# A change to a kernel

A Trainium2 kernel in raw Bass. Each change is traced through the code before it is run; then its result is given, and at the end why.

## The inputs

From the reference program:

~~~python
D_MODEL = 1024
BATCH = 1
SEQ = 2048
DEPTH = 1
DEC_BATCH = 8
DEC_SEQ = 8
PAST_LEN = 8192
PAGE_SIZE = 128
HEAD_DIM = 64
H_A = 8
Q_LORA = 384
KV_LORA = 256
QK_NOPE = 64
QK_ROPE = 32
V_HEAD = 64
H_B = 4
DILATED_PATTERNS = ((128, 1), (512, 4), (2048, 16))
WIN_MAX = 2048
ROT_DIM = HEAD_DIM // 4
H_C = 4
N_MEM = 256
MIX_A = H_A * V_HEAD
MIX_B = H_B * HEAD_DIM
MIX_C = H_C * HEAD_DIM
MIX_WIDTH = MIX_A + MIX_B + MIX_C
ROPE_THETA = 500000.0
EPS = 1e-6
Q_BLOCK = 128
ATT_SCALE = HEAD_DIM ** -0.5
MLA_SCALE = (QK_NOPE + QK_ROPE) ** -0.5
PROJ_SIZES = (Q_LORA, KV_LORA, QK_ROPE, MIX_B, MIX_B, MIX_B, MIX_C, MIX_WIDTH)
D_PROJ = sum(PROJ_SIZES)
SPLIT_POINTS = tuple(int(c) for c in np.cumsum(PROJ_SIZES)[:-1])
kernel_name = 'hymba_mla_dilated_memxattn_decode_step'
_drawn_inputs = setup_inputs
def setup_inputs(seed: int = 0) -> dict:
    key = jax.random.key(seed)
    ks = jax.random.split(key, 21)
    n_pages = PAST_LEN // PAGE_SIZE
    n_used = DEC_BATCH * n_pages
    n_pool = n_used + n_used // 4
    buf_len = min(WIN_MAX, PAST_LEN)
    def normal(k, shape, scale=1.0):
        return jax.random.normal(k, shape, jnp.float32) * scale
    def gain(k, n):
        return 1.0 + normal(k, (DEPTH, n), 0.01)
    page_table = jax.random.permutation(ks[5], n_pool)[:n_used].reshape(DEC_BATCH, n_pages).astype(jnp.int32)
    return {
        'x_prompt': normal(ks[0], (BATCH, SEQ, D_MODEL)),
        'x_sample': normal(ks[1], (DEC_BATCH, DEC_SEQ, D_MODEL)),
        'mem_prompt': normal(ks[2], (BATCH, N_MEM, D_MODEL)),
        'cache_ckv': normal(ks[3], (DEPTH, n_pool, PAGE_SIZE, KV_LORA)),
        'cache_krope': normal(ks[4], (DEPTH, n_pool, PAGE_SIZE, QK_ROPE)),
        'page_table': page_table,
        'cache_win_k': normal(ks[6], (DEPTH, DEC_BATCH, buf_len, H_B, HEAD_DIM)),
        'cache_win_v': normal(ks[7], (DEPTH, DEC_BATCH, buf_len, H_B, HEAD_DIM)),
        'cache_mem_k': normal(ks[8], (DEPTH, DEC_BATCH, N_MEM, H_C, HEAD_DIM)),
        'cache_mem_v': normal(ks[9], (DEPTH, DEC_BATCH, N_MEM, H_C, HEAD_DIM)),
        'norm_in': gain(ks[10], D_MODEL),
        'w_in': normal(ks[11], (DEPTH, D_MODEL, D_PROJ), D_MODEL ** -0.5),
        'q_a_norm': gain(ks[12], Q_LORA),
        'w_uq': normal(ks[13], (DEPTH, Q_LORA, H_A, QK_NOPE + QK_ROPE), Q_LORA ** -0.5),
        'kv_a_norm': gain(ks[14], KV_LORA),
        'w_uk': normal(ks[15], (DEPTH, KV_LORA, H_A, QK_NOPE), KV_LORA ** -0.5),
        'w_uv': normal(ks[16], (DEPTH, KV_LORA, H_A, V_HEAD), KV_LORA ** -0.5),
        'mem_norm': gain(ks[17], D_MODEL),
        'w_mem_kv': normal(ks[18], (DEPTH, D_MODEL, 2 * MIX_C), D_MODEL ** -0.5),
        'w_out': normal(ks[19], (DEPTH, MIX_WIDTH, D_MODEL), MIX_WIDTH ** -0.5),
        'norm_final': 1.0 + normal(ks[20], (D_MODEL,), 0.01),
    }
def setup_inputs(seed=0):
    import zlib
    import numpy as np
    out = dict(_drawn_inputs(seed))
    spreads = {}
    factors = {'cache_ckv': 7.248,
     'cache_krope': 8.0,
     'norm_in': 5.728,
     'q_a_norm': 8.0,
     'kv_a_norm': 5.792,
     'mem_norm': 5.769,
     'norm_final': 5.872}
    for name, (base, spread) in spreads.items():
        noise = np.random.default_rng([zlib.crc32(name.encode()), seed]).standard_normal(out[name].shape)
        drawn = base * np.exp(spread * noise) if base else spread * noise
        out[name] = jnp.asarray(drawn.astype(out[name].dtype))
    for name, factor in factors.items():
        out[name] = (out[name] * factor).astype(out[name].dtype)
    return out
~~~

## The kernel

This version passes the check below. Parts that the changes do not touch are left out, as marked.

~~~python
from contextlib import ExitStack
import numpy as np
import concourse.bass as bass
from concourse import mybir
F32 = mybir.dt.float32
F32R = mybir.dt.float32r
I32 = mybir.dt.int32
ALU = mybir.AluOpType
ACT = mybir.ActivationFunctionType
AXX = mybir.AxisListType.X
P = 128
D = 1024
DK = D // P
SEQ = 2048
NT_PROMPT = SEQ // P
DEC_B, DEC_T = 8, 8
NS = DEC_B * DEC_T
NT = NT_PROMPT + 1
TOK = NT * P
H_A, NOPE, ROPE, VH = 8, 64, 32, 64
QL, KVL = 384, 256
H_B, H_C, HD = 4, 4, 64
ROT = HD // 4
NMEM = 256
MIX_A = H_A * VH
# ... lines 26 to 32 left out
CHUNKS = [(0, QL + ROPE), (QL + ROPE, KVL + 256), (QL + ROPE + KVL + 256, 512), (QL + ROPE + KVL + 256 + 512, 256)]
W_COLS = sum(n for _, n in CHUNKS)
NC = len(CHUNKS)
# ... lines 36 to 40 left out
    def sb(self, name, shape, dt=F32):
        return self.stack.enter_context(self.nc.sbuf_tensor(f"{self.prefix}_{name}", shape, dt, side=self.side))
    def ps(self, name, shape):
        return self.stack.enter_context(self.nc.psum_tensor(f"{self.prefix}_{name}", shape, F32))
    def sem(self, name):
        self.sems.append(self.nc.alloc_semaphore(f"{self.prefix}_{name}"))
        return self.sems[-1]
# ... lines 48 to 51 left out
def mm3(pe, out, lhs, rhs, start, stop):
    (lh, ll), (rh, rl) = lhs, rhs
    pe.matmul(out, lh, rh, start=start, stop=False)
    pe.matmul(out, lh, rl, start=False, stop=False)
    return pe.matmul(out, ll, rh, start=False, stop=stop)
def input_projection(nc, io, in_rms, mkT, mv):
    RAW = 3
    with ExitStack() as stack:
        b = Buffers(nc, stack, "proj")
        w_hi = b.sb("w_hi", [P, DK, W_COLS], F32R)
        w_lo = b.sb("w_lo", [P, DK, W_COLS], F32R)
        w_raw = b.sb("w_raw", [P, RAW, W_COLS])
        gain = b.sb("gain", [P, DK])
        kv_gain = b.sb("kv_gain", [P, KVL])
        q_gain = b.sb("q_gain", [P, QL])
        ident = b.sb("ident", [P, P])
        x_raw = b.sb("x_raw", [P, 2, DK, P])
        x_hi = b.sb("x_hi", [P, 2, DK, P], F32R)
        x_lo = b.sb("x_lo", [P, 2, DK, P], F32R)
        rows = b.sb("rows", [P, 2, D])
        rot = b.sb("rot", [P, 2, 48])
        junk = b.sb("junk", [P, QL + KVL])
        ss, v, sq, r = (b.sb(n, [P, 2, 3]) for n in ("ss", "v", "sq", "r"))
        rv = b.sb("rv", [P, 1])
        cq = b.sb("cq", [P, 2, QL])
# ... lines 77 to 89 left out
        mem_w = w_raw[:].rearrange("p r c -> p (r c)")[:, 0:DK * 512].rearrange("p (k c) -> p k c", c=512)
        mem_kv = mem_rows[:, :, 0:512]
        mem_ss, mem_v, mem_sq, mem_r = (b.sb(n, [P, MT]) for n in ("mem_ss", "mem_v", "mem_sq", "mem_r"))
        acc = b.ps("acc", [P, NC, 512])
        tr = b.ps("tr", [P, 2, 4, P])
        mem_acc = b.ps("mem_acc", [P, MT, 512])
        mem_loaded, mem_gained, mem_squared, mem_mean, mem_root, mem_inverse, mem_projected, mem_kept, mem_turned, mem_stored = (
# ... lines 97 to 103 stand in the diff
        proj_done, stats_done, v_done, sq_done, r_done = (
            b.sem(n) for n in ("proj_done", "stats_done", "v_done", "sq_done", "r_done"))
        act_evac, dve_evac, staging_free, rope_done = (
            b.sem(n) for n in ("act_evac", "dve_evac", "staging_free", "rope_done"))
        tr_done, tr_evac, featT_free, stored, featT_stored, chain = (
            b.sem(n) for n in ("tr_done", "tr_evac", "featT_free", "stored", "featT_stored", "chain"))
        CHAIN = 9
# ... lines 111 to 120 stand in the diff
                sp.dma_start(x_raw[:, u, :, :], io["xT"].rearrange("(k p) t -> p k t", p=P)[:, :, bass.ds(n * P, P)]).then_inc(x_loaded[u], 16)
# ... lines 122 to 132 stand in the diff
                t = bass.ds(n * P, P)
                sp.dma_start(io["ckv_out"][t, :], ckv[:, u, :]).then_inc(stored, 16)
                sp.dma_start(io["kr_out"][t, :], kr[:, u, :]).then_inc(stored, 16)
# ... lines 136 to 138 left out
                sp.sem_inc(staging_free, 1)
            sp.sem_inc(staging_free, 2)
            load(1, 0, 1)
            sp.wait_ge(w_low, DK)
# ... lines 143 to 146 left out
            with sp.Fori(1, NT_PROMPT // 2) as i:
                for u in range(2):
                    load(i * 2 + u, i, u)
                    store(i * 2 + u - 2, u)
            load(NT_PROMPT, NT_PROMPT // 2, 0)
            for n in range(NT_PROMPT - 2, NT):
# ... lines 153 to 158 left out
        def _(pool):
            def store(n, u):
# ... lines 161 to 170 left out
                pool.sem_inc(featT_free, 3)
            pool.sem_inc(featT_free, 3)
            with pool.Fori(0, NT_PROMPT // 2) as i:
                for u in range(2):
                    store(i * 2 + u, u)
            store(NT_PROMPT, 0)
        @block.scalar
# ... lines 178 to 184 stand in the diff
                act.activation(x_hi[:, u, :, :], x_raw[:, u, :, :], ACT.Copy).then_inc(x_high, 1)
            def tile(n, k, u, last=False):
                act.wait_ge(rows_loaded[u], k * 16 + 16)
                act.activation(rows[:, u, :], rows[:, u, :], ACT.Square, accum_out=ss[:, u, 0:1]).then_inc(rows_used, 1)
                act.wait_ge(proj_done, n * NC + 2 * NC + 1)
                act.activation(junk[:, 0:QL], acc[:, 0, 0:QL], ACT.Square, accum_out=ss[:, u, 1:2])
                act.wait_ge(proj_done, n * NC + 2 * NC + 2)
                act.activation(junk[:, QL:], acc[:, 1, 0:KVL], ACT.Square, accum_out=ss[:, u, 2:3]).then_inc(stats_done, 1)
                act.wait_ge(v_done, n + 1)
                act.activation(sq[:, u, 0:1], v[:, u, 0:1], ACT.Sqrt)
                act.activation(sq[:, u, 1:2], v[:, u, 1:2], ACT.Sqrt)
                act.activation(sq[:, u, 2:3], v[:, u, 2:3], ACT.Sqrt).then_inc(sq_done, 1)
                if not last:
                    split(n + 1, k if u == 0 else k + 1, 1 - u)
                act.wait_ge(r_done, n + 1)
                act.wait_ge(staging_free, n + 1)
                act.wait_ge(dve_evac, n * 2 + 3)
                act.activation(kr_in[:, u, :], acc[:, 0, QL:QL + ROPE], ACT.Copy, scale=r[:, u, 0:1]).then_inc(act_evac, 1)
                act.wait_ge(dve_evac, n * 2 + 4)
                act.activation(qkb[:, u, 0:H_B, :], acc[:, 1, KVL:].rearrange("p (h d) -> p h d", d=HD), ACT.Copy, scale=r[:, u, 0:1]).then_inc(act_evac, 1)
                act.wait_ge(proj_done, n * NC + 2 * NC + 3)
                act.activation(qkb[:, u, H_B:, :], acc[:, 2, 0:256].rearrange("p (h d) -> p h d", d=HD), ACT.Copy, scale=r[:, u, 0:1])
# ... lines 207 to 216 stand in the diff
            tile(NT_PROMPT, NT_PROMPT // 2, 0, last=True)
            act.wait_ge(mem_loaded, 64)
            for t in range(MT):
# ... lines 220 to 223 left out
            for t in range(MT):
                act.wait_ge(mem_projected, t + 1)
                act.activation(mem_kv[:, t, :], mem_acc[:, t, :], ACT.Copy, scale=mem_r[:, t:t + 1]).then_inc(mem_kept, 1)
            act.wait_ge(mem_kept, MT)
            act.activation(mv[:], mem_kv[:, :, 256:512], ACT.Copy).then_inc(mem_kept, 1)
        @block.vector
        def _(dve):
            dve.sem_inc(x_low, 2)
            dve.sem_inc(rope_done, 2)
            dve.sem_inc(dve_evac, 2)
            dve.sem_inc(tr_evac, 2)
            def split(n, u):
                dve.wait_ge(x_high, n + 1)
                dve.tensor_tensor(x_lo[:, u, :, :], x_raw[:, u, :, :], x_hi[:, u, :, :].bitcast(F32), ALU.subtract).then_inc(x_low, 1)
            def tile(n, u, last=False):
# ... lines 239 to 246 left out
                link(dve.tensor_scalar(v[:, u, 1:2], ss[:, u, 1:2], rv[:, 0:1], 1.0 / QL, ALU.mult, ALU.mult))
                link(dve.tensor_scalar(v[:, u, 2:3], ss[:, u, 2:3], rv[:, 0:1], 1.0 / KVL, ALU.mult, ALU.mult))
                dve.tensor_scalar(v[:, u, 1:3], v[:, u, 1:3], EPS, None, ALU.add).then_inc(v_done, 1)
                if not last:
                    split(n + 1, 1 - u)
# ... lines 252 to 256 left out
                dve.scalar_tensor_tensor(cq[:, u, :], acc[:, 0, 0:QL], r[:, u, 1:2], q_gain[:], ALU.mult, ALU.mult).then_inc(dve_evac, 1)
                dve.scalar_tensor_tensor(ckv[:, u, :], acc[:, 1, 0:KVL], r[:, u, 2:3], kv_gain[:], ALU.mult, ALU.mult).then_inc(dve_evac, 1)
                dve.wait_ge(act_evac, n * NC + NC + 1)
                c16, s16 = rot[:, u, 0:16], rot[:, u, 16:32]
                x1, x2 = kr_in[:, u, 0:16], kr_in[:, u, 16:32]
                for j, (a, t) in enumerate(((x1, c16), (x2, s16), (x2, c16), (x1, s16))):
                    ins = dve.tensor_tensor(rt[:, j, :], a, t, ALU.mult)
                link(ins)
                dve.tensor_tensor(kr[:, u, 0:16], rt[:, 0, :], rt[:, 1, :], ALU.subtract)
                link(dve.tensor_tensor(kr[:, u, 16:32], rt[:, 2, :], rt[:, 3, :], ALU.add))
                dve.wait_ge(act_evac, n * NC + NC + 3)
                c8 = rot[:, u:u + 1, 32:40].broadcast_to([P, 2 * H_B, 8])
                s8 = rot[:, u:u + 1, 40:48].broadcast_to([P, 2 * H_B, 8])
                y1, y2 = qkb[:, u, :, 0:8], qkb[:, u, :, 8:16]
                for j, (a, t) in enumerate(((y1, c8), (y2, s8), (y2, c8), (y1, s8))):
                    ins = dve.tensor_tensor(bt[:, j, :, :], a, t, ALU.mult)
                link(ins)
                dve.tensor_tensor(y1, bt[:, 0, :, :], bt[:, 1, :, :], ALU.subtract)
                dve.tensor_tensor(y2, bt[:, 2, :, :], bt[:, 3, :, :], ALU.add).then_inc(rope_done, 1)
                for g in range(3):
# ... lines 277 to 279 left out
                    if g == 1:
                        dve.tensor_copy(featT[0:ROPE, g, 3, :], tr[0:ROPE, f, 3, :])
                        dve.tensor_copy(featT[:, g, 0:3, :], tr[:, f, 0:3, :]).then_inc(tr_evac, 1)
# ... lines 283 to 293 stand in the diff
            dve.wait_ge(mem_loaded, 64)
            for k in range(DK):
                dve.tensor_scalar(mem_w[:, k, :], mem_w[:, k, :], mem_gain[:, k:k + 1], None, ALU.mult).then_inc(mem_gained, 1)
            tile(NT_PROMPT, 0, last=True)
# ... lines 298 to 305 left out
        def _(pe):
            pe.sem_inc(proj_done, 2 * NC)
            def project(n, u, c):
                if c == 0:
                    pe.wait_ge(x_low, n + 3)
                pe.wait_ge(act_evac, n * NC + c + 1)
                if c < 2:
                    pe.wait_ge(dve_evac, n * 2 + c + 1)
                c0, width = CHUNKS[c]
                for k in range(DK):
                    mm = mm3(pe, acc[:, c, 0:width], (x_hi[:, u, k, :], x_lo[:, u, k, :]),
                             (w_hi[:, k, c0:c0 + width], w_lo[:, k, c0:c0 + width]), k == 0, k == DK - 1)
                mm.then_inc(proj_done, 1)
            def transposes(n, u):
                pe.wait_ge(rope_done, n + 3)
                pe.wait_ge(act_evac, n * NC + 2 * NC)
# ... lines 322 to 325 left out
                for g, srcs in enumerate(groups):
                    pe.wait_ge(tr_evac, n * 3 + g + 1)
                    for j, src in enumerate(srcs):
                        rws = ROPE if g == 1 and j == 3 else P
                        mm = pe.transpose(tr[0:rws, (u + g) % 2, j, :], src, ident[:])
                    mm.then_inc(tr_done, 1)
            def tile(n, u):
                project(n, u, 0)
                project(n, u, 1)
                transposes(n - 1, 1 - u)
                project(n, u, 2)
                project(n, u, 3)
# ... lines 338 to 350 stand in the diff
            pe.wait_ge(mem_gained, DK)
            for t in range(MT):
                for k in range(DK):
# ... lines 354 to 357 left out
            for h in range(2):
                for t in range(MT):
                    mm = pe.transpose(mem_acc[:, 0, h * NMEM + t * P:h * NMEM + (t + 1) * P], mem_kv[:, t, h * P:(h + 1) * P], ident[:])
            mm.then_inc(mem_turned, 1)
def prompt_windows_and_memory(nc, io, mkT, mv):
    REC = 256 + 2 * H_B
    NBUF = 4
    with ExitStack() as stack:
# ... lines 366 to 368 left out
        xT = b.sb("xT", [P, 2, SEQ])
        mask = b.sb("mask", [P, 2 * P])
        zeros = b.sb("zeros", [P, 2 * P])
        ident = b.sb("ident", [P, P])
# ... lines 373 to 389 left out
        turned = b.ps("turned", [P, 2, H_B, 2, HD])
        outs = b.ps("outs", [P, 4, P])
        back = b.ps("back", [P, 512])
        consts, loaded, x_first, x_rest = b.sem("consts"), b.sem("loaded"), b.sem("x_first"), b.sem("x_rest")
        staged, scores_done, masked, biased, exp_done = (
            b.sem(n) for n in ("staged", "scores_done", "masked", "biased", "exp_done"))
        turned_done, turned_act, turned_dve, out_done, out_kept, back_done, result_done, dropped, part_done = (
            b.sem(n) for n in ("turned_done", "turned_act", "turned_dve", "out_done", "out_kept", "back_done", "result_done", "dropped", "part_done"))
# ... lines 398 to 411 left out
        def run(eng, slot, drain, drain_first=False):
            def front(s, q):
                slot(q, 0, q, s, SEGS[s], [j for j in range(drain + 1) if j <= q], True)
            def behind(s, q):
                slot(NT_PROMPT + q, NT_PROMPT // NBUF, q, s, SEGS[s], [j for j in range(drain + 1) if j > q], False)
            for s, seg in enumerate(SEGS):
# ... lines 418 to 424 left out
                with eng.Fori(1, NT_PROMPT // NBUF) as i:
                    for q in range(NBUF):
                        slot(i * NBUF + q, i, q, s, seg, list(range(drain + 1)), False)
# ... lines 428 to 443 left out
        def _(sp):
            blocks = lambda f: io["featT"].rearrange("(f p) t -> p f t", p=P)[:, f:f + 2, 0:SEQ]
            sp.dma_start(xT[:, :, 0:NBUF * P], blocks(FB_QC)[:, :, 0:NBUF * P]).then_inc(x_first, 16)
            sp.dma_start(ident[:], io["ident"]).then_inc(consts, 16)
            sp.dma_start(xT[:, :, NBUF * P:], blocks(FB_QC)[:, :, NBUF * P:]).then_inc(x_rest, 16)
# ... lines 449 to 451 left out
            def slot(w, i, q, s, seg, stages, first):
                if 0 in stages and seg != "mem":
                    if not (s == 1 and first):
                        sp.wait_ge(out_done, s * NT_PROMPT + w - NBUF + 1)
                    n = blocks_of(seg, q, first)
                    for j in range(n):
                        at = 2 - n + j
                        if seg == "d4":
                            rows = token_rows(io["wv_out"], seg, w, i, q - (n - 1 - j))
                        elif seg == "d1":
                            rows = io["wv_out"][bass.ds((w - (n - 1 - j)) * P, P), :]
                        else:
                            rows = token_rows(io["wv_out"], seg, w, i, q)
                        sp.dma_start(v_tile[:, q, at, :], rows).then_inc(v_loaded[q], 32 // n)
                    if seg == "d1":
                        sp.wait_ge(stored[q], (s * NBUF + i) * 16)
                        if first and q == 0:
                            for u in range(NBUF):
                                sp.wait_ge(stored[u], (s - 1) * NBUF * 16)
                        if first and q == NBUF - 1:
                            for u in range(NBUF):
                                sp.wait_ge(stored[u], s * NBUF * 16)
                        sp.dma_start(rec[:, q, 1, :], token_rows(io["pat16"], seg, w, i, q)).then_inc(rec_loaded[q], 16)
                        sp.dma_start(rec[:, q, 2, :], token_rows(io["pat4"], seg, w, i, q)).then_inc(rec_loaded[q], 16)
                if 3 in stages:
                    v = w - 3
                    u, qq = (q - 3) % NBUF, q
                    iv = i if q >= 3 else i - 1
                    sp.wait_ge(result_done, s * NT_PROMPT + v + 1)
                    if seg in ("d16", "d4"):
                        dst = io["pat16" if seg == "d16" else "pat4"]
                        sp.dma_start(token_rows(dst, seg, v, iv, u), rec[:, u, 0, :]).then_inc(stored[u], 16)
                    else:
                        c0 = MIX_A if seg == "d1" else MIX_A + 256
                        sp.dma_start(io["mix"][bass.ds(v * P, P), c0:c0 + 256], out[:, u, :]).then_inc(stored[u], 16)
                if stages == [3] and s == len(SEGS) - 1:
                    for u in range(NBUF):
                        sp.wait_ge(stored[u], (s + 1) * NBUF * 16)
            run(sp, slot, 3)
        @block.gpsimd
        def _(pool):
            pool.memset(zeros[:], 0.0).then_inc(zeroed, 1)
            def add_patterns(v, qv, s):
# ... lines 495 to 497 left out
                for g in (1, 2):
                    pool.tensor_tensor(weighted[:, u, g, :].rearrange("p (h d) -> p h d", d=HD), rec[:, qv, g, 0:256].rearrange("p (h d) -> p h d", d=HD),
                                       part[:, qv, g, :].rearrange("p (h o) -> p h o", o=1).broadcast_to([P, H_B, HD]), ALU.mult).then_inc(patterns_weighted, 1)
                pool.wait_ge(patterns_weighted, 2 * v + 2)
                pool.tensor_tensor(added[:, u, :], weighted[:, u, 1, :], weighted[:, u, 2, :], ALU.add).then_inc(pair_added, 1)
            def slot(w, i, q, s, seg, stages, first):
                if 0 in stages:
                    stage(w, i, q, s, seg, first)
                if 2 in stages and seg == "d1":
                    add_patterns(w - 2, (q - 2) % NBUF, s)
            def stage(w, i, q, s, seg, first):
# ... lines 509 to 513 left out
                if seg == "mem":
                    pool.wait_ge(x_first if first else x_rest, 16)
# ... lines 516 to 522 left out
        def _(pe):
            pe.wait_ge(consts, 16)
            def slot(w, i, q, s, seg, stages, first):
# ... lines 526 to 551 left out
                if 1 in stages:
# ... lines 553 to 558 left out
                    pe.sem_inc(ready_to_turn, 1)
# ... lines 560 to 564 left out
                    mm.then_inc(turned_done, 1)
# ... lines 566 to 575 left out
        def _(act):
            def slot(w, i, q, s, seg, stages, first):
                base = s * NT_PROMPT
                if 2 in stages:
                    v, u = w - 2, q % 2
                    act.wait_ge(out_done, base + v + 1)
                    if not (s == 0 and first and q < 4):
                        act.wait_ge(back_done, base + v - 1)
                    act.activation(outT[:, u, :, :], outs[:, 0:2, :], ACT.Copy).then_inc(out_kept, 1)
                if 1 in stages:
                    v, qv = w - 1, (q - 1) % NBUF
                    n, u = blocks_of(seg, qv, first and q >= 1), qv % 2
                    act.wait_ge(turned_done, base + v + 1)
                    if not (s == 0 and first and q < 3):
                        act.wait_ge(out_done, base + v - 1)
                    act.activation(probsT[:, u, :, 2 - n:, 0:HD], turned[:, 0, :, 2 - n:, :], ACT.Copy).then_inc(turned_act, 1)
                if 0 in stages:
                    n, u = blocks_of(seg, q, first), q % 2
                    act.wait_ge(biased, base + w + 1)
                    for h in range(H_B):
                        pr = probs[:, u, h, (2 - n) * P:]
                        e = act.activation(pr, pr, ACT.Exp, bias=bias[:, u, h:h + 1], scale=ATT_SCALE,
                                           accum_out=rec[:, q, 0, 256 + H_B + h:256 + H_B + h + 1])
                    e.then_inc(exp_done, 1)
                    if seg == "d1":
                        act.wait_ge(dropped, w + 1)
                        act.activation(part[:, q, :, :], drop[:, q, :, :], ACT.Exp, scale=ATT_SCALE).then_inc(part_done, 1)
            run(act, slot, 2, drain_first=True)
        @block.vector
        def _(dve):
# ... lines 606 to 609 left out
            def slot(w, i, q, s, seg, stages, first):
# ... lines 611 to 670 left out
        rows = H_A * DEC_T
# ... lines 672 to 675 left out
        self.acc = b.sb("acc", [P, DEC_B, KVL])
        self.rows_of = b.sb("rows_of", [P, DEC_B * (PAST // (8 * PAGE))], I32)
def prompt_latent_projections(nc, io, val, sample):
    CH = 512
# ... lines 680 to 684 left out
    BANKS = 7
# ... lines 686 to 691 left out
    with ExitStack() as stack:
# ... lines 693 to 720 left out
        ident = b.sb("ident", [P, P])
# ... lines 722 to 727 left out
        acc = b.ps("acc", [P, BANKS, CH])
# ... lines 729 to 1035 left out
def prompt_latent_attention(nc, io, val):
    SB = 4
    CH = SB * P
# ... lines 1039 to 1041 left out
    def width(u, j, c):
# ... lines 1043 to 1057 left out
    def order():
        cost = {"turn": 0.5, "value": 0.85, "back": 0.45}
        share = sum(0.705 * width(*s) / CH for s in SCORES) / sum(cost[what] for phase in phases() for what, u, p in phase)
        m, scored, turned = 0, 0.0, 0.0
# ... lines 1062 to 1080 left out
    with ExitStack() as stack:
# ... lines 1082 to 1093 left out
        ident = b.sb("ident", [P, P])
# ... lines 1095 to 1099 left out
        turned = b.ps("turned", [P, 2, 2, CH])
        outs = b.ps("outs", [P, 2, CH])
        consts, k_loaded, q_loaded0, q_loaded1 = (b.sem(n) for n in ("consts", "k_loaded", "q_loaded0", "q_loaded1"))
# ... lines 1103 to 1180 left out
        def _(pe):
# ... lines 1182 to 1205 left out
            def turn(u, p):
                i = UNITS[u][1]
                r = ring_at["turn", u, p]
                if r == 0:
                    pe.wait_ge(consts, 16)
                pe.wait_ge(exp_done, SB * u + SB)
                slot_free(r)
                for kb in range(2):
                    at = 2 * p + kb
                    for j in range(max(0, at - SB * i) if i or at > 1 else 0, SB):
                        for lane in range(2):
                            rows = slice(64 * lane, 64 * lane + 64)
                            mm = pe.transpose(turned[:, r % 2, lane, (kb * SB + j) * 64:(kb * SB + j + 1) * 64],
                                              probs[i][rows, j, at * P:(at + 1) * P], ident[rows, rows])
                mm.then_inc(ring_done, 1)
# ... lines 1221 to 1232 left out
            def back(u):
# ... lines 1234 to 1367 left out
        self.gain = b.sb("gain", [P, DK])
# ... lines 1369 to 1371 left out
        self.junk, self.y, self.rows = spare[:, D:], self.raw[:, 0, :], self.raw[:, 1:3, :]
        self.gate_loaded, self.x_loaded = b.sem("gate_loaded"), b.sem("x_loaded")
def sample_attention(nc, io, sample, late):
# ... lines 1375 to 1406 left out
    with ExitStack() as stack:
        b = Buffers(nc, stack, "dec")
        rows_of = sample.rows_of
        ident = b.sb("ident", [P, P])
# ... lines 1411 to 1419 left out
        q_lat, q_rot, nb, total, acc = sample.q_lat, sample.q_rot, sample.nb, sample.total, sample.acc
# ... lines 1421 to 1445 left out
        turned = b.ps("turned", [P, 4, 512])
# ... lines 1447 to 1452 left out
        ident_loaded, consts = b.sem("ident_loaded"), b.sem("consts")
# ... lines 1454 to 1669 left out
        def _(act):
            def keep_keys(n, c):
# ... lines 1672 to 1674 left out
                act.activation(lanes_of(n, c, 0), turned_of(n, c, 0), ACT.Copy).then_inc(k_act, 1)
            def keep_probs(n):
# ... lines 1677 to 1679 left out
                act.activation(pT[:, n % 2, :, Q:], halves_turned[1], ACT.Copy).then_inc(pT_act, 1)
# ... lines 1681 to 1696 left out
            for n in range(N):
# ... lines 1698 to 1712 left out
                if n in WIN_PARTS:
                    act.wait_ge(win_link, WIN_LINKS)
                    for s in WIN_PARTS[n]:
                        act.activation(acc_win[0:W, 0, s, 0:KVL], acc_win[0:W, 0, s, 0:KVL], ACT.Copy, scale=w_win[:, 0, s:s + 1]).then_inc(win_act, 1)
                        act.activation(acc_win[Q:Q + W, 1, s, 0:KVL], acc_win[Q:Q + W, 1, s, 0:KVL], ACT.Copy, scale=mem_inv[Q:Q + W, s:s + 1]).then_inc(mem_scaled, 1)
# ... lines 1718 to 1721 left out
        def _(dve):
# ... lines 1723 to 1735 left out
            def maxima(n):
# ... lines 1737 to 1739 left out
                if kind != "past":
# ... lines 1741 to 1743 left out
                    dve.sem_inc(ready_to_mask, 1)
# ... lines 1745 to 1755 left out
            def accumulate(n):
# ... lines 1757 to 1766 left out
                dve.scalar_tensor_tensor(acc[:, s, :], acc[:, s, :], shrink[:, l:l + 1], outs[:, 0:KVL], ALU.mult, ALU.add).then_inc(acc_done, 1)
# ... lines 1768 to 1797 left out
            def past_falls(some, across, k):
# ... lines 1799 to 1803 left out
                dve.tensor_tensor(fall[:, 0, some], nb[:, some, NG], low[:, some], ALU.subtract).then_inc(fin_link, 1)
                dve.tensor_tensor(fall[:, 1, some], across[:, 0, some], low[:, some], ALU.subtract).then_inc(fin_link, 1)
            def past_shares(some, across, k):
# ... lines 1807 to 1814 left out
                dve.tensor_tensor(shared[:, some, :], ident2[:].rearrange("p (o q) -> p o q", o=1).broadcast_to([P, count, Q]),
                                  share[:, some].rearrange("p (s o) -> p s o", o=1).broadcast_to([P, count, Q]), ALU.mult).then_inc(fin_link, 1)
            def window_falls():
# ... lines 1818 to 1822 left out
                for k, ap in enumerate((first, second, rest)):
                    dve.tensor_tensor(w_win[:, k, :], ap, low_win[:], ALU.subtract).then_inc(win_link, 1)
            def window_shares():
# ... lines 1826 to 1832 left out
                dve.tensor_tensor(w_win[:], w_win[:], den_win[:].rearrange("q (o s) -> q o s", o=1).broadcast_to([W, 3, DEC_B]), ALU.mult).then_inc(win_link, 1)
# ... lines 1834 to 1879 left out
def output_projection(nc, io, in_rms, late):
    with ExitStack() as stack:
        b = Buffers(nc, stack, "fin")
        wg_hi, wg_lo, wo_hi, wo_lo = (b.sb(n, [P, DK, D], F32R) for n in ("wg_hi", "wg_lo", "wo_hi", "wo_lo"))
        gain = late.gain
        f_gain = b.sb("f_gain", [P, D])
        ident = b.sb("ident", [P, P])
        x_raw, junk, out, rows = late.x, late.junk, late.y, late.rows
        x_hi = b.sb("x_hi", [P, DK, P], F32R)
# ... lines 1889 to 1896 stand in the diff
        y = b.ps("y", [P, 2, 512])
        consts, w_high, w_low = b.sem("consts"), b.sem("w_high"), b.sem("w_low")
        out_loaded = [b.sem(f"out_loaded{k}") for k in range(DK)]
        rows_loaded = [b.sem(f"rows_loaded{i}") for i in range(2)]
        x_loaded, mix_loaded, x_high, x_low = (b.sem(n) for n in ("x_loaded", "mix_loaded", "x_high", "x_low"))
        gate_done, silu_done, gated_done, turned_done, high_done, low_done, y_done = (
            b.sem(n) for n in ("gate_done", "silu_done", "gated_done", "turned_done", "high_done", "low_done", "y_done"))
# ... lines 1904 to 1908 left out
        def _(sp):
            sp.dma_start(ident[:], io["ident"]).then_inc(consts, 16)
            sp.dma_start(f_gain[:], io["final_gain"].rearrange("(o n) -> o n", o=1).broadcast_to([P, D])).then_inc(consts, 16)
            def load_x(n):
                sp.wait_ge(x_low, n + 1)
                sp.dma_start(x_raw, io["xT"].rearrange("(k p) t -> p k t", p=P)[:, :, bass.ds(n * P, P)]).then_inc(x_loaded, 16)
            def load(n, u):
                t = bass.ds(n * P, P)
                sp.wait_ge(gated_done, n + 1)
                sp.dma_start(mix[:], io["mix"][t, :]).then_inc(mix_loaded, 16)
                sp.wait_ge(normed, n + 1)
                sp.dma_start(rows[:, u, :], io["x"][t, :]).then_inc(rows_loaded[u], 16)
            sp.dma_start(mix[:], io["mix"][0:P, :]).then_inc(mix_loaded, 16)
            load_x(1)
            for k in range(DK):
                sp.wait_ge(w_low, k + 1)
                sp.dma_start(late.raw[:, k, :], io["w_out"][k * P:(k + 1) * P, :]).then_inc(out_loaded[k], 16)
            sp.wait_ge(w_low, W)
            sp.dma_start(rows[:, 0, :], io["x"][0:P, :]).then_inc(rows_loaded[0], 16)
            with sp.Fori(0, NT_PROMPT // 2 - 1) as i:
                load(i * 2 + 1, 1)
                load_x(i * 2 + 2)
                load(i * 2 + 2, 0)
                load_x(i * 2 + 3)
            load(NT_PROMPT - 1, 1)
            load_x(NT_PROMPT)
            load(NT_PROMPT, 0)
        @block.gpsimd
        def _(pool):
            pool.sem_inc(out_free, 1)
            with pool.Fori(0, NT) as n:
# ... lines 1940 to 1942 left out
                pool.sem_inc(out_free, 1)
        def run(eng, slot, then=None):
            slot(0, 0, 0, back=False)
            if then:
                then()
            with eng.Fori(0, (NT - 3) // 2) as i:
# ... lines 1949 to 1960 stand in the diff
            act.wait_ge(late.x_loaded, 16)
            act.activation(x_hi[:], late.x, ACT.Copy).then_inc(x_high, 1)
            act.wait_ge(late.gate_loaded, 16 * 5)
            for j in range(DK):
                act.activation(wg_hi[:, j, :], late.raw[:, j, :], ACT.Copy, scale=gain[:, j:j + 1]).then_inc(w_high, 1)
            def split_out():
# ... lines 1967 to 1985 stand in the diff
                    act.wait_ge(meansq, n)
                    act.activation(sq[:, 1 - u:2 - u], v[:, 1 - u:2 - u], ACT.Sqrt).then_inc(root, 1)
            run(act, slot, split_out)
        @block.vector
        def _(dve):
            dve.sem_inc(x_low, 1)
            dve.sem_inc(gated_done, 1)
            dve.sem_inc(low_done, 2)
            dve.sem_inc(summed, 2)
            dve.sem_inc(normed, 2)
            def split_out():
# ... lines 1997 to 2003 stand in the diff
            dve.wait_ge(x_high, 1)
            dve.tensor_tensor(x_lo[:], late.x, x_hi[:].bitcast(F32), ALU.subtract)
            dve.tensor_copy(rms[:, 0:1], in_rms[:, 0:1]).then_inc(x_low, 1)
            for j in range(DK):
                dve.wait_ge(w_high, j + 1)
# ... lines 2009 to 2030 stand in the diff
                    dve.tensor_scalar(v[:, w:w + 1], ss[:, w:w + 1], 1.0 / D, EPS, ALU.mult, ALU.add).then_inc(meansq, 1)
                    dve.wait_ge(root, n)
                    dve.reciprocal(r[:, w:w + 1], sq[:, w:w + 1]).then_inc(inverted, 1)
                    dve.wait_ge(inverted, n)
                    dve.wait_ge(out_free, n)
                    dve.scalar_tensor_tensor(out, rows[:, w, :], r[:, w:w + 1], f_gain[:], ALU.mult, ALU.mult).then_inc(normed, 1)
            run(dve, slot, split_out)
        @block.tensor
# ... lines 2039 to 2045 stand in the diff
                pe.wait_ge(silu_done, n * 2 + c + 1)
                cols = slice(c * 512, (c + 1) * 512)
                for k in range(DK):
                    mm = mm3(pe, gate[:, c, :], (x_hi[:, k, :], x_lo[:, k, :]), (wg_hi[:, k, cols], wg_lo[:, k, cols]), k == 0, k == DK - 1)
                mm.then_inc(gate_done, 1)
            def turn(n):
                pe.wait_ge(gated_done, n + 2)
                for c in range(2):
                    pe.wait_ge(low_done, n * 2 + c + 1)
# ... lines 2055 to 2068 stand in the diff
            pe.wait_ge(silu_done, 2)
            for k in range(DK):
                pe.wait_ge(w_low, k + 1)
                for c in range(2):
                    cols = slice(c * 512, (c + 1) * 512)
                    mm = mm3(pe, gate[:, c, :], (x_hi[:, k, :], x_lo[:, k, :]), (wg_hi[:, k, cols], wg_lo[:, k, cols]), k == 0, k == DK - 1)
# ... lines 2075 to 2087 stand in the diff
    with ExitStack() as stack:
        b = Buffers(nc, stack, "keep")
        in_rms = b.sb("in_rms", [P, NT])
# ... lines 2091 to 2110 left out
def window_multiplicity():
    rows = [16 * (16 * g + p % 16) + p // 16 for g in range(6) for p in range(P)] + list(range(1536, WIN + DEC_T))
    mult = np.zeros((DEC_T, len(rows)), np.float32)
    at = {r: j for j, r in enumerate(rows)}
# ... lines 2115 to 2167 left out
    arrays, io = {}, {}
# ... lines 2169 to 2171 left out
        io[name] = nc.dram_tensor(f"in_{name}", a.shape, mybir.dt.from_np(a.dtype), kind="ExternalInput").ap()
    for name, shape in OUTS.items():
        io[name] = nc.dram_tensor(name, shape, F32, kind="ExternalOutput").ap()
    for name, shape in SCRATCH.items():
        io[name] = nc.dram_tensor(name, shape, F32).ap()
# ... lines 2177 to 2186 left out
~~~

## The check

Each version is built for the chip and then run in the instruction-level simulator with its race detector on. The run must end, and the outputs must be finite and agree with the reference within bounds. A version can fail by a data race, a semaphore race, a deadlock, NaN or inf, wrong values, a read of memory that it has not written, or a refusal by the build. The simulator fills memory that was never written with NaN and refuses most reads of bytes that still belong to an earlier tile.

## Change 1, to the kernel above

~~~diff
--- before.py
+++ after.py
@@ -97,7 +97,7 @@
             b.sem(n) for n in ("mem_loaded", "mem_gained", "mem_squared", "mem_mean", "mem_root", "mem_inverse", "mem_projected", "mem_kept",
                                "mem_turned", "mem_stored"))
         w_loaded = [b.sem(f"w_loaded{i}") for i in range(RAW)]
-        w_high, w_low, consts = b.sem("w_high"), b.sem("w_low"), b.sem("consts")
+        w_high, w_low, gained, x_first, consts = (b.sem(n) for n in ("w_high", "w_low", "gained", "x_first", "consts"))
         x_loaded = [b.sem(f"x_loaded{i}") for i in range(2)]
         rows_loaded = [b.sem(f"rows_loaded{i}") for i in range(2)]
         rows_used, x_high, x_low = b.sem("rows_used"), b.sem("x_high"), b.sem("x_low")
@@ -111,10 +111,11 @@
         block = stack.enter_context(nc.Block())
         @block.sync
         def _(sp):
-            sp.dma_start(gain[:], io["in_gain"]).then_inc(consts, 16)
-            sp.dma_start(ident[:], io["ident"]).then_inc(consts, 16)
-            sp.dma_start(kv_gain[:], io["kv_gain"].rearrange("(o n) -> o n", o=1).broadcast_to([P, KVL])).then_inc(consts, 16)
-            sp.dma_start(q_gain[:], io["q_gain"].rearrange("(o n) -> o n", o=1).broadcast_to([P, QL])).then_inc(consts, 16)
+            sp.dma_start(gain[:], io["in_gain"]).then_inc(gained, 16)
+            def load_weights(k):
+                if k >= RAW:
+                    sp.wait_ge(w_low, k - RAW + 1)
+                sp.dma_start(w_raw[:, k % RAW, :], io["w_in"][k * P:(k + 1) * P, :]).then_inc(w_loaded[k % RAW], 16)
             def load(n, k, u):
                 sp.wait_ge(x_low, n + 1)
                 sp.wait_ge(rope_done, n + 1)
@@ -122,11 +123,21 @@
                 sp.dma_start(rot[:, u, :], io["rot"][bass.ds(n * P, P), :]).then_inc(x_loaded[u], 16)
                 sp.wait_ge(rows_used, n + 1)
                 sp.dma_start(rows[:, u, :], io["x"][bass.ds(n * P, P), :]).then_inc(rows_loaded[u], 16)
-            load(0, 0, 0)
-            for k in range(DK):
-                if k >= RAW:
-                    sp.wait_ge(w_low, k - RAW + 1)
-                sp.dma_start(w_raw[:, k % RAW, :], io["w_in"][k * P:(k + 1) * P, :]).then_inc(w_loaded[k % RAW], 16)
+            load_weights(0)
+            sp.wait_ge(x_low, 1)
+            sp.dma_start(x_raw[:, 0, :, :], io["xT"].rearrange("(k p) t -> p k t", p=P)[:, :, 0:P]).then_inc(x_first, 16)
+            sp.sem_inc(x_loaded[0], 16)
+            for k in range(1, RAW):
+                load_weights(k)
+            sp.wait_ge(rope_done, 1)
+            sp.dma_start(rot[:, 0, :], io["rot"][0:P, :]).then_inc(x_loaded[0], 16)
+            sp.wait_ge(rows_used, 1)
+            sp.dma_start(rows[:, 0, :], io["x"][0:P, :]).then_inc(rows_loaded[0], 16)
+            sp.dma_start(ident[:], io["ident"]).then_inc(consts, 16)
+            sp.dma_start(kv_gain[:], io["kv_gain"].rearrange("(o n) -> o n", o=1).broadcast_to([P, KVL])).then_inc(consts, 16)
+            sp.dma_start(q_gain[:], io["q_gain"].rearrange("(o n) -> o n", o=1).broadcast_to([P, QL])).then_inc(consts, 16)
+            for k in range(RAW, DK):
+                load_weights(k)
             def store(n, u):
                 sp.wait_ge(rope_done, n + 3)
                 sp.wait_ge(act_evac, NC * n + 2 * NC)
@@ -178,7 +189,6 @@
         def _(act):
             act.sem_inc(rows_used, 2)
             act.sem_inc(act_evac, NC)
-            act.wait_ge(consts, 64)
             def split(n, k, u):
                 act.wait_ge(x_loaded[u], k * 32 + 32)
                 act.wait_ge(proj_done, n * NC + NC)
@@ -207,10 +217,15 @@
                 act.activation(vb[:, u, :], acc[:, 2, 256:512], ACT.Copy, scale=r[:, u, 0:1]).then_inc(act_evac, 1)
                 act.wait_ge(proj_done, n * NC + 2 * NC + 4)
                 act.activation(qc[:, u, :], acc[:, 3, 0:256], ACT.Copy, scale=r[:, u, 0:1]).then_inc(act_evac, 1)
-            split(0, 0, 0)
+            act.wait_ge(gained, 16)
             for k in range(DK):
                 act.wait_ge(w_loaded[k % RAW], 16 * (k // RAW + 1))
                 act.activation(w_hi[:, k, :], w_raw[:, k % RAW, :], ACT.Copy, scale=gain[:, k:k + 1]).then_inc(w_high, 1)
+                if k == 0:
+                    act.wait_ge(x_first, 16)
+                    act.activation(x_hi[:, 0, :, :], x_raw[:, 0, :, :], ACT.Copy).then_inc(x_high, 1)
+            act.wait_ge(consts, 48)
+            act.wait_ge(x_loaded[0], 32)
             with act.Fori(0, NT_PROMPT // 2) as i:
                 for u in range(2):
                     tile(i * 2 + u, i, u)
@@ -283,11 +298,12 @@
                     else:
                         dve.tensor_copy(featT[:, g, :, :], tr[:, f, :, :]).then_inc(tr_evac, 1)
                 assert links[0] == CHAIN
-            split(0, 0)
             for k in range(DK):
                 dve.wait_ge(w_high, k + 1)
                 dve.scalar_tensor_tensor(w_lo[:, k, :], w_raw[:, k % RAW, :], gain[:, k:k + 1], w_hi[:, k, :].bitcast(F32),
                                          ALU.mult, ALU.subtract).then_inc(w_low, 1)
+                if k == 0:
+                    split(0, 0)
             with dve.Fori(0, NT_PROMPT // 2) as i:
                 for u in range(2):
                     tile(i * 2 + u, u)
@@ -338,13 +354,21 @@
             pe.wait_ge(x_low, 3)
             pe.wait_ge(act_evac, NC)
             pe.wait_ge(dve_evac, 2)
-            for k in range(DK):
+            def first(c, k):
+                c0, width = CHUNKS[c]
+                return mm3(pe, acc[:, c, 0:width], (x_hi[:, 0, k, :], x_lo[:, 0, k, :]),
+                           (w_hi[:, k, c0:c0 + width], w_lo[:, k, c0:c0 + width]), k == 0, k == DK - 1)
+            by_chunk = 3
+            for k in range(DK - by_chunk):
                 pe.wait_ge(w_low, k + 1)
-                for c, (c0, width) in enumerate(CHUNKS):
-                    mm = mm3(pe, acc[:, c, 0:width], (x_hi[:, 0, k, :], x_lo[:, 0, k, :]),
-                             (w_hi[:, k, c0:c0 + width], w_lo[:, k, c0:c0 + width]), k == 0, k == DK - 1)
-                    if k == DK - 1:
-                        mm.then_inc(proj_done, 1)
+                for c in range(NC):
+                    first(c, k)
+            for c in range(NC):
+                for k in range(DK - by_chunk, DK):
+                    if c == 0:
+                        pe.wait_ge(w_low, k + 1)
+                    mm = first(c, k)
+                mm.then_inc(proj_done, 1)
             with pe.Fori(0, NT_PROMPT // 2) as i:
                 tile(i * 2 + 1, 1)
                 tile(i * 2 + 2, 0)
@@ -1889,8 +1913,8 @@
         x_lo = b.sb("x_lo", [P, DK, P], F32R)
         mix = b.sb("mix", [P, D])
         gated = b.sb("gated", [P, D])
-        m_hi = b.sb("m_hi", [P, 2, 4, P], F32R)
-        m_lo = b.sb("m_lo", [P, 2, 4, P], F32R)
+        m_hi = b.sb("m_hi", [P, 2, 2, 4, P], F32R)
+        m_lo = b.sb("m_lo", [P, 2, 2, 4, P], F32R)
         rms, ss, v, sq, r = (b.sb(n, [P, 2]) for n in ("rms", "ss", "v", "sq", "r"))
         gate = b.ps("gate", [P, 2, 512])
         turned = b.ps("turned", [P, 2, 4, P])
@@ -1949,12 +1973,12 @@
                 slot(i * 2 + 1, i, 1)
                 slot(i * 2 + 2, i + 1, 0)
             slot(NT - 2, (NT - 2) // 2, 1)
-            slot(NT - 1, (NT - 1) // 2, 0, ahead=False)
-            slot(NT, NT // 2, 1, front=False, ahead=False)
+            slot(NT - 1, (NT - 1) // 2, 0, ahead=False, last=True)
+            slot(NT, NT // 2, 1, front=False, ahead=False, split=False)
         @block.scalar
         def _(act):
             act.sem_inc(silu_done, 2)
-            def split(n):
+            def split_x(n):
                 act.wait_ge(x_loaded, n * 16)
                 act.wait_ge(gate_done, n * 2 + 1)
                 act.activation(x_hi[:], x_raw, ACT.Copy).then_inc(x_high, 1)
@@ -1967,19 +1991,23 @@
                 for j in range(DK):
                     act.wait_ge(out_loaded[j], 16)
                     act.activation(wo_hi[:, j, :], late.raw[:, j, :], ACT.Copy).then_inc(w_high, 1)
-            def slot(n, k, u, front=True, ahead=True, back=True):
-                if back:
-                    for c in range(2):
-                        act.wait_ge(turned_done, n * 2 + c)
-                        act.wait_ge(y_done, n * 2 - 1)
-                        act.activation(m_hi[:, c, :, :], turned[:, c, :, :], ACT.Copy).then_inc(high_done, 1)
+            def split_mixed(n, u):
+                for c in range(2):
+                    act.wait_ge(turned_done, n * 2 + c)
+                    act.wait_ge(y_done, n * 2 - 1)
+                    act.activation(m_hi[:, 1 - u, c, :, :], turned[:, c, :, :], ACT.Copy).then_inc(high_done, 1)
+            def slot(n, k, u, front=True, ahead=True, back=True, split=True, last=False):
+                if back and split:
+                    split_mixed(n, u)
                 if front:
                     for c in range(2):
                         act.wait_ge(gate_done, n * 2 + c + 2)
                         act.wait_ge(turned_done, n * 2 + 1)
                         act.activation(gated[:, c * 512:(c + 1) * 512], gate[:, c, :], ACT.Silu, scale=rms[:, u:u + 1]).then_inc(silu_done, 1)
                 if ahead:
-                    split(n + 1)
+                    split_x(n + 1)
+                if last:
+                    split_mixed(n + 1, 1 - u)
                 if back:
                     act.wait_ge(summed, n * 2 + 2)
                     act.activation(junk, rows[:, 1 - u, :], ACT.Square, accum_out=ss[:, 1 - u:2 - u]).then_inc(squared, 1)
@@ -1997,7 +2025,7 @@
                 for j in range(DK):
                     dve.wait_ge(w_high, DK + j + 1)
                     dve.tensor_tensor(wo_lo[:, j, :], late.raw[:, j, :], wo_hi[:, j, :].bitcast(F32), ALU.subtract).then_inc(w_low, 1)
-            def split(n, u):
+            def split_x(n, u):
                 dve.wait_ge(x_high, n + 1)
                 dve.tensor_tensor(x_lo[:], x_raw, x_hi[:].bitcast(F32), ALU.subtract)
                 dve.tensor_copy(rms[:, u:u + 1], in_rms[:, bass.ds(n, 1)]).then_inc(x_low, 1)
@@ -2009,22 +2037,26 @@
                 dve.scalar_tensor_tensor(wg_lo[:, j, :], late.raw[:, j, :], gain[:, j:j + 1], wg_hi[:, j, :].bitcast(F32),
                                          ALU.mult, ALU.subtract).then_inc(w_low, 1)
             dve.wait_ge(consts, 32)
-            def slot(n, k, u, front=True, ahead=True, back=True):
-                if back:
-                    for c in range(2):
-                        dve.wait_ge(high_done, n * 2 - 1 + c)
-                        dve.tensor_tensor(m_lo[:, c, :, :], turned[:, c, :, :], m_hi[:, c, :, :].bitcast(F32), ALU.subtract).then_inc(low_done, 1)
+            def split_mixed(n, u):
+                for c in range(2):
+                    dve.wait_ge(high_done, n * 2 - 1 + c)
+                    dve.tensor_tensor(m_lo[:, 1 - u, c, :, :], turned[:, c, :, :], m_hi[:, 1 - u, c, :, :].bitcast(F32), ALU.subtract).then_inc(low_done, 1)
+            def slot(n, k, u, front=True, ahead=True, back=True, split=True, last=False):
+                if back and split:
+                    split_mixed(n, u)
                 if front:
                     dve.wait_ge(silu_done, n * 2 + 4)
                     dve.wait_ge(mix_loaded, n * 16 + 16)
                     dve.tensor_tensor(gated[:], gated[:], mix[:], ALU.mult).then_inc(gated_done, 1)
                 if ahead:
-                    split(n + 1, 1 - u)
+                    split_x(n + 1, 1 - u)
+                if last:
+                    split_mixed(n + 1, 1 - u)
                 if back:
                     w = 1 - u
                     dve.wait_ge(rows_loaded[w], k * 16 + 16 * u)
                     for c in range(2):
-                        dve.wait_ge(y_done, n * 2 + c)
+                        dve.wait_ge(y_done, n * 2 + c + 2)
                         part = rows[:, w, c * 512:(c + 1) * 512]
                         dve.tensor_tensor(part, part, y[:, c, :], ALU.add).then_inc(summed, 1)
                     dve.wait_ge(squared, n)
@@ -2039,7 +2071,7 @@
         def _(pe):
             pe.sem_inc(gate_done, 1)
             pe.sem_inc(turned_done, 1)
-            pe.sem_inc(y_done, 1)
+            pe.sem_inc(y_done, 3)
             def gates(n, c):
                 if c == 0:
                     pe.wait_ge(x_low, n + 2)
@@ -2055,14 +2087,16 @@
                     for j in range(4):
                         mm = pe.transpose(turned[:, c, j, :], gated[:, (4 * c + j) * P:(4 * c + j + 1) * P], ident[:])
                     mm.then_inc(turned_done, 1)
-            def project(n):
+            def project(n, u, between=None):
                 pe.wait_ge(low_done, n * 2 + 4)
                 pe.wait_ge(w_low, W)
                 for c in range(2):
+                    if c and between:
+                        between()
                     pe.wait_ge(summed, n * 2 + c + 1)
                     cols = slice(c * 512, (c + 1) * 512)
                     for k in range(DK):
-                        mm = mm3(pe, y[:, c, :], (m_hi[:, k // 4, k % 4, :], m_lo[:, k // 4, k % 4, :]),
+                        mm = mm3(pe, y[:, c, :], (m_hi[:, u, k // 4, k % 4, :], m_lo[:, u, k // 4, k % 4, :]),
                                  (wo_hi[:, k, cols], wo_lo[:, k, cols]), k == 0, k == DK - 1)
                     mm.then_inc(y_done, 1)
             pe.wait_ge(x_low, 2)
@@ -2075,13 +2109,17 @@
                     if k == DK - 1:
                         mm.then_inc(gate_done, 1)
             pe.wait_ge(consts, 32)
-            with pe.Fori(1, NT) as n:
+            def tile(n, u, between=None):
                 gates(n, 0)
                 turn(n - 1)
                 gates(n, 1)
-                project(n - 1)
-            turn(NT - 1)
-            project(NT - 1)
+                project(n - 1, u, between)
+            with pe.Fori(0, (NT - 3) // 2) as i:
+                tile(i * 2 + 1, 0)
+                tile(i * 2 + 2, 1)
+            tile(NT - 2, 0)
+            tile(NT - 1, 1, between=lambda: turn(NT - 1))
+            project(NT - 1, 0)
 SCRATCH = {"featT": (FB_N * P, TOK), "mix": (TOK, D), "pat16": (SEQ, 264), "pat4": (SEQ, 264),
            "mla_qn": (H_A * NOPE, SEQ), "mla_qr": (H_A * ROPE, SEQ), "mla_k": (H_A * NOPE, SEQ)}
 def program(nc, io):
~~~

### Trace

1. Inventory, in diff order.
 - Input projection: new semaphores `gained`, `x_first`. `consts` carries three DMAs instead of four.
 - SP: after `gain`, weight 0 goes first, then tile 0's x on `x_first` with `sp.sem_inc(x_loaded[0], 16)`, weights 1 and 2, rot, rows, constants, weights 3 to 7.
 - ACT: `wait_ge(consts, 64)` is dropped. `gained` is waited first, the x split follows weight 0, and `consts` 48 and `x_loaded[0]` 32 precede the loop.
 - DVE: `split(0, 0)` follows w_lo 0.
 - PE: k 0..4 for all chunks, then k 5..7 chunk by chunk.
 - Output projection: `m_hi`, `m_lo` get a leading 2. `split_mixed`, `split_x`, `last` and `split` appear, `y_done` starts at 3, and PE runs by pairs with `between`.

2. Does the start of the input phase stall? SP issues w_raw 0 and waits `x_low` 1, which DVE's initial 2 meets. `rope_done` 1 and `rows_used` 1 are also met by initial increments. ACT needs `gained` 16 and `w_loaded[0]` 16, writes w_hi 0, then needs `x_first` 16, already issued. DVE takes w_high 1, writes w_lo 0 (w_low=1), then `split(0, 0)` needs x_high 1, which ACT gives with no DVE dependence. SP's weight 3 needs w_low 1, weight 7 needs w_low 5, while the loads ahead need nothing later. No cycle.

3. Ring of w_raw: weight 3 overwrites slot 0 after w_low 1. DVE's read is finished then, and ACT's read preceded w_high 1. `w_loaded[0]` goes 16, 32, 48 for k=0, 3, 6, each DMA issued after the previous was consumed, so no wait can be filled by two flights.

4. Is `x_loaded[0]` miscounted? Tile 0 gives 16 from `sem_inc` and 16 from rot, total 32. `load(2, 1, 0)` waits `x_low` 3 and `rope_done` 3; the latter needs DVE's rope work on tile 0, whose inputs ACT gives only after `wait_ge(x_loaded[0], 32)`. Then `split(2, 1, 0)` waits 64 = 32 + 32. Count and order hold. The skill page on DMA says a DMA semaphore should be dedicated and zero at first DMA use; here an instruction increment of 16 precedes the DMA. In arithmetic it is harmless, since the first wait needs the full 32 and only rot remains variable. The Trainium skill does not name a refusal for this mix, so a small risk remains.

5. What did the removed `consts` wait protect? `gain` now has `gained`: ACT waits directly, DVE through w_high. `q_gain`, `kv_gain` are read by DVE after r, which comes from sq_done, behind ACT's `consts` 48. `ident` is read by PE after rope_done 3, also behind ACT. rot is read after `act_evac` 5, again behind ACT. x_raw for DVE's split is covered by x_high, behind `x_first`. The omitted `proj_done` 4 wait in tile 0's split was met by the initial 8 and x_hi has no earlier reader.

6. PE first tile: k=0..4 wait w_low 1..5. With c=0, k=5, 6, 7 wait w_low 6, 7, 8; c=1..3 then need nothing. start is only at k=0 and stop at k=7 per chunk. The four groups lie in four 2 KiB banks, so each start clears only its own bank's bits. `mm.then_inc(proj_done, 1)` runs four times: 8 to 12, as before. ACT reading bank 0 at 9 meets PE in banks 1 to 3 only.

7. Parity of the m buffers. NT=17, so the loops give slots 1..14, then 15, 16, 17. Slot n splits tile n-1 into index `1 - u`: slot 1 (u=1) index 0, slot 2 (u=0) index 1, slot 16 index 1 for tile 15, and `split_mixed(17, 1)` index 0 for tile 16. PE: tile(1, 0) projects 0 from 0, tile(2, 1) projects 1 from 1, tile(15, 0) projects 14, tile(16, 1) projects 15, final `project(16, 0)`. All agree.

8. May ACT overwrite m_hi too early? After `project(m)`, y_done is 3+2(m+1). Split n reuses the buffer of tile n-3 and waits 2n-1 = 3+2(n-2), exactly project(n-3) complete. n=2 waits 3, met initially; n=8 waits 15, project(5); n=17 waits 33, project(14). m_lo follows through high_done. The reader needs low_done 2n+4 = 2+2(n+1), exact at n=0 (4) and n=16 (36).

9. DVE's y reads: wait 2n+c+2 for tile n-1 chunk c, which increments to 3+2(n-1)+c+1, equal. Slot 1: 4, 5; slot 17: 36, 37. PE writes y bank c after `summed` 2n+c+1 = 2+2(n-1)+c+1, the prior tile's add. Bank order between PE and DVE is kept.

10. Tail, the likeliest deadlock. PE does gates(16), turn(15), project(15) c=0 (y_done 34), then turn(16): gated_done 18 and low_done 33, 34. DVE slot 16 gives low_done 34 and gated_done 18 before its back part, with silu from gate_done 34, 35 and turned_done 33. turn(16) lifts turned_done to 34, 35; ACT splits after y_done 33; DVE waits high_done 33, 34. PE then needs summed 32 for c=1, tile 14's add, finished in slot 15. DVE's back waits y_done 34, 35, available. project(16) needs low_done 36 and summed 33, 34, given by slot 16. No cycle. Slot 17 has `split=False`, so no double split, and its ACT wait is summed 36.

11. turned banks: turn(n) chunk c waits low_done 2n+c+1, after both engines read that bank for tile n-1. DVE reads a bank only after ACT's high_done for it, while ACT is at the other bank.

12. Space. m_hi and m_lo add 4 KiB each. Visible: four weights 131072 B; f_gain, x_hi, x_lo, mix, gated 5x4096=20480; ident 512; m_hi, m_lo 16384; total 168448. late.raw, if DK rows, is 32768, and a spare of two rows 8192: 209408 B, against about 208 KiB = 212992. Small vectors fit the roughly 3,400 B left. The declarations of raw, spare and anything else kept live are left out, so this total is not certain. Names are consistent: `split` the flag no longer collides with `split_x`.

13. Forecast: the counts close at every boundary. The riskiest new access is ACT's `m_hi[:, 1 - u, ...]` write while PE projects, closed by `act.wait_ge(y_done, n * 2 - 1)` with the start value 3. Remaining doubt is space in step 12, then the mixed semaphore of step 4. A pass is expected.

Verdict before the run: it passes the check (chance of passing: 84 in 100).

### Result

The version passed the check. It also gave the right result on a Trainium2 chip.

## Why change 1 passed

A near version failed with a semaphore race:

~~~text
SemaphoreRace: Activation (I-331) waits for semaphore $117 proj_x_loaded0 >= 16, which can be met by SP (I-55) (incremented it to 16) and also by SP (I-59) (incremented it to 32): on hardware the wait may pass after either.
~~~

From that version to this one:

~~~diff
--- before.py
+++ after.py
@@ -98,5 +98,5 @@
                                "mem_turned", "mem_stored"))
         w_loaded = [b.sem(f"w_loaded{i}") for i in range(RAW)]
-        w_high, w_low, gained, consts = b.sem("w_high"), b.sem("w_low"), b.sem("gained"), b.sem("consts")
+        w_high, w_low, gained, x_first, consts = (b.sem(n) for n in ("w_high", "w_low", "gained", "x_first", "consts"))
         x_loaded = [b.sem(f"x_loaded{i}") for i in range(2)]
         rows_loaded = [b.sem(f"rows_loaded{i}") for i in range(2)]
@@ -126,5 +126,6 @@
             load_weights(0)
             sp.wait_ge(x_low, 1)
-            sp.dma_start(x_raw[:, 0, :, :], io["xT"].rearrange("(k p) t -> p k t", p=P)[:, :, 0:P]).then_inc(x_loaded[0], 16)
+            sp.dma_start(x_raw[:, 0, :, :], io["xT"].rearrange("(k p) t -> p k t", p=P)[:, :, 0:P]).then_inc(x_first, 16)
+            sp.sem_inc(x_loaded[0], 16)
             for k in range(1, RAW):
                 load_weights(k)
@@ -222,5 +223,5 @@
                 act.activation(w_hi[:, k, :], w_raw[:, k % RAW, :], ACT.Copy, scale=gain[:, k:k + 1]).then_inc(w_high, 1)
                 if k == 0:
-                    act.wait_ge(x_loaded[0], 16)
+                    act.wait_ge(x_first, 16)
                     act.activation(x_hi[:, 0, :, :], x_raw[:, 0, :, :], ACT.Copy).then_inc(x_high, 1)
             act.wait_ge(consts, 48)
~~~

The place most easily broken is ACT's split of tile 0, now inside the weight loop after weight 0 and without the wait for `rot`. It needs only `x_raw`, while SP also has the `rot` DMA in flight, and nothing makes SP wait for the first before it issues the second.

In the near version both added 16 to `x_loaded[0]` and ACT waited for 16. The message says that wait can be met by SP's I-55 (to 16) or I-59 (to 32): the x and `rot` DMAs, the first two additions that SP makes to `x_loaded[0]`. The Trainium skill's page on DMA gives the chip's side: up to 16 engines finish independently, so two DMAs in flight on one semaphore can fill the count before either has fully landed.

Here x has `x_first` to itself, with one producer and one wait, `act.wait_ge(x_first, 16)`. `sp.sem_inc(x_loaded[0], 16)` stands in for the moved count, so `act.wait_ge(x_loaded[0], 32)` can pass only when all 16 of `rot` have arrived. The later `k * 32 + 32` waits stay exact: `split(2, 1, 0)` waits for 64. `load(2, 1, 0)` waits for `rope_done` 3, behind ACT's wait for 32, so it cannot add early.

DVE's read of `x_raw` follows through `x_high`. The rule comes from the message and the skill page.

The trace in hindsight. The forecast was right. Step 4 decided most: it recounts `x_loaded[0]` as 16 + 16 = 32, then 64. It never asks whether the first split could wait on a count shared with `rot`, which is what `x_first` prevents; step 2 only notes that the DMA is issued. Step 13 named the `m_hi` overwrite as riskiest; its count in step 8 holds, 2n-1 = 3+2(n-2).

The passes in simulator and on chip settle the space doubt of step 12, which rested on left-out declarations, and step 4's doubt that the build might refuse the instruction increment before the DMA. Step 5 leaned partly on left-out DVE lines for the path from `sq_done` to `r`.

To carry over. When a wait is moved earlier so that it needs only the first of two DMAs in flight, check that this DMA has a semaphore to which the other does not add, and that the shared semaphore's later absolute counts are still made up.
